# A change to a kernel

A Trainium2 kernel in Tile. Each change is traced through the code before it is run; then its result is given, and at the end why.

## The inputs

From the reference program:

~~~python
D_MODEL = 1024
BATCH = 1
SEQ = 1024
DEPTH = 2
N_MIXERS = 2
HEAD_DIM_A = 64
DIL_GROUPS = ((128, 1), (512, 4), (2048, 16))
HEADS_PER_GROUP_A = 6
N_HEADS_A = HEADS_PER_GROUP_A * len(DIL_GROUPS)
WIDTH_A = N_HEADS_A * HEAD_DIM_A
N_BUCKETS = 32
T5_MAX_DISTANCE = 1024
N_HEADS_B = 16
QK_NOPE_DIM = 64
QK_ROPE_DIM = 32
V_HEAD_DIM = 64
Q_LORA_RANK = 256
KV_LORA_RANK = 128
WIDTH_B = N_HEADS_B * V_HEAD_DIM
IN_B = Q_LORA_RANK + KV_LORA_RANK + QK_ROPE_DIM + WIDTH_B
ROPE_THETA = 10000.0
Q_BLOCK = 128
DEPTH_A = (DEPTH + N_MIXERS - 1) // N_MIXERS
DEPTH_B = DEPTH // N_MIXERS
DEEPNORM_ALPHA = (2.0 * DEPTH) ** 0.25
DEEPNORM_BETA = (8.0 * DEPTH) ** -0.25
LN_EPS = 1e-5
RMS_EPS = 1e-6
NEG_INF = -1e30
DA_HEADS = 4
DA_QK_DIM = 64
DA_V_DIM = 2 * DA_QK_DIM
DA_ROT_DIM = DA_QK_DIM // 4
ROPE_THETA_2 = 500000.0
RET_HEADS = 4
RET_QK_DIM = 32
RET_V_DIM = 2 * RET_QK_DIM
RET_THETA = 10000.0
RET_CHUNK = 128
POOL_GROUPS = 4
POOL_DIM = 64
IN_WIDTH = 2560
D_FF = 2816
def setup_inputs(seed=0):
    out = dict(first_inputs(seed))
    for name, value in second_inputs(seed + 1).items():
        if name != "x":
            out[name + "_2"] = value
    return out
def setup_inputs(seed=0):
    import zlib
    import numpy as np
    out = dict(_drawn_inputs(seed))
    spreads = {}
    factors = {'rel_bias': 8.0, 'ada_b': 8.0, 'b_q_norm': 8.0, 'b_w_uq': 7.866, 'b_kv_norm': 8.0}
    for name, (base, spread) in spreads.items():
        noise = np.random.default_rng([zlib.crc32(name.encode()), seed]).standard_normal(out[name].shape)
        drawn = base * np.exp(spread * noise) if base else spread * noise
        out[name] = __import__('jax').numpy.asarray(drawn.astype(out[name].dtype))
    for name, factor in factors.items():
        out[name] = (out[name] * factor).astype(out[name].dtype)
    return out
~~~

## The kernel

This version passes the check below. Parts that the changes do not touch are left out, as marked.

~~~python
import itertools
import math
from contextlib import ExitStack, contextmanager
import numpy as np
import concourse.bass as bass
import concourse.bacc as bacc
import concourse.tile as tile
from concourse import bass_utils, mybir
from concourse.masks import make_identity
F32 = mybir.dt.float32
F32R = mybir.dt.float32r
I32 = mybir.dt.int32
AF = mybir.ActivationFunctionType
OP = mybir.AluOpType
# ... lines 15 to 17 left out
P = 128
S = 1024
D = 1024
NT = 8
KT = 8
NEG = -1e30
WA = 1152
DILS = (1, 4, 16)
ALPHA = 4.0 ** 0.25
HB = 16
IN_B = 1440
DFF = 2816
NCT = DFF // P
def host_constants():
# ... lines 32 to 34 left out
    for g, dil in enumerate(DILS):
        for i in range(512):
            off = i - 255
            if abs(off) > 64:
                oh[32, g, i] = 1.0
                continue
# ... lines 41 to 86 left out
class UT:
    def __init__(self, k, name):
        self.hi = [k.ut.tile([P, 4, KT, P], F32R, tag=f"uh{h}", name=f"uh{h}_{name}") for h in range(2)]
        self.lo = [k.ut.tile([P, 4, KT, P], F32R, tag=f"ul{h}", name=f"ul{h}_{name}") for h in range(2)]
    def rhs(self, part, half, kt):
        return (self.hi if part == 0 else self.lo)[half][:, :, kt, :]
    def lhs(self, part, t, kt):
        return (self.hi if part == 0 else self.lo)[t // 4][:, t % 4, kt, :]
class Pools:
    def __init__(self, rest, tags):
        self.rest, self.tags = rest, tags
    def tile(self, shape, dtype, **kw):
        return self.tags.get(kw.get("tag"), self.rest).tile(shape, dtype, **kw)
class TagPool:
    def __init__(self, k, ctx, name, bufs, side):
        self.k, self.ctx, self.name, self.bufs, self.side, self.pools = k, ctx, name, bufs, side, {}
    def reserve(self, *tags):
        for t in tags:
            self.pools[t] = self.k.pool(self.ctx, f"{self.name}_{t}", bufs=self.bufs, side=self.side)
    def tile(self, shape, dtype, **kw):
        t = kw.get("tag") or kw["name"]
        if t.startswith("dconst"):
            return self.pools["dconst"].tile(shape, dtype, **kw)
        if t not in self.pools:
            self.reserve(t)
        return self.pools[t].tile(shape, dtype, **kw)
PASSES = ((1, 0), (0, 0), (0, 1))
class Kern:
    def __init__(self, nc, tc, ins, out):
# ... lines 116 to 118 left out
        self.pin = False
        self.ps = Pools(None, {})
    def mm(self, *args, **kw):
        ins = self.nc.tensor.matmul(*args, **kw)
        if self.pin:
            self.tc.keep_in_program_order(ins)
    def tr(self, *args):
        ins = self.nc.tensor.transpose(*args)
        if self.pin:
            self.tc.keep_in_program_order(ins)
    def nm(self, s):
        self.n += 1
        return f"{s}_{self.n}"
    def pool(self, ctx, name, bufs=1, space=None, side="left"):
        kw = {} if space is None else {"space": space}
# ... lines 134 to 136 left out
    def tags(self, ctx, name, bufs=1, side="left"):
# ... lines 138 to 142 left out
    def pp(self, tag, bufs, shape=None):
        return self.ps.tile(shape or [P, 512], F32, tag=tag, bufs=bufs, name=self.nm(tag))
    def raw(self, shape=None):
        return self.wr.tile(shape or [P, 1024], F32, tag="wr", bufs=5, name=self.nm("wr"))
    def split(self, hi, lo, src, scale=None):
        nc = self.nc
        if scale is None:
# ... lines 150 to 154 left out
    def wsplit(self, hi, lo, raw, eng=None, cut=1):
        self.nc.vector.tensor_copy(hi, raw)
        n = hi.shape[-1] // cut
        for c in range(cut):
            cs = slice(c * n, (c + 1) * n)
            (eng or self.nc.gpsimd).tensor_tensor(lo[..., cs], raw[..., cs], hi[..., cs].bitcast(F32), OP.subtract)
    def bcast_load(self, dst, row):
        self.nc.sync.dma_start(dst, row.partition_broadcast(P))
    def load_w(self, pool, w, c0, n, kts=KT, tag="w", bufs=None, dve=0, cut=1):
        nc = self.nc
        step = min(kts, max(1, 1024 // n))
        res = []
        kw = {} if bufs is None else {"bufs": bufs}
        for k0 in range(0, kts, step):
            m = min(step, kts - k0)
            r = self.raw([P, step, n])
            nc.sync.dma_start(r[:, :m], w[k0 * P:(k0 + m) * P, c0:c0 + n].rearrange("(k p) n -> p k n", p=P))
            hi = pool.tile([P, step, n], F32R, tag=tag + "h", name=self.nm(tag + "h"), **kw)
            lo = pool.tile([P, step, n], F32R, tag=tag + "l", name=self.nm(tag + "l"), **kw)
            eng = nc.vector if dve and (k0 // step) % dve == 0 else nc.gpsimd
            self.wsplit(hi[:, :m], lo[:, :m], r[:, :m], eng, cut)
            res += [(hi[:, j], lo[:, j]) for j in range(m)]
        return res
    def gemm_T(self, w, ut, out, cols=slice(0, P)):
# ... lines 179 to 190 stand in the diff
        for kt in range(kts):
            for a, b in PASSES:
                self.mm(ps, lhs(b, kt), w[kt][a][:, cols], start=(m == 0), stop=(m == 3 * kts - 1))
                m += 1
    def transposes(self, dst, src, n):
        for k in range(n):
            self.tr(dst[:, k], src[:, k * P:(k + 1) * P], self.ident)
    def to_T(self, src, ut, t):
        for h in range(2):
            ps = self.pp("t", 2, [P, 4, P])
            self.transposes(ps, src[:, h * 512:(h + 1) * 512], 4)
            ks = slice(h * 4, h * 4 + 4)
            self.split(ut.hi[t // 4][:, t % 4, ks], ut.lo[t // 4][:, t % 4, ks], ps)
    def rsqrt(self, y, v, pool, src=None, mul=1.0, eps=0.0):
        nc = self.nc
        t = pool.tile(list(v.shape), F32, tag="rs", bufs=4, name=self.nm("rs"))
        yi = y.bitcast(I32)
        if src is not None:
            nc.vector.tensor_scalar(v, src, mul, eps, OP.mult, OP.add)
        nc.vector.tensor_scalar(yi, v.bitcast(I32), 1, None, OP.arith_shift_right)
        if v.shape[-1] == 1 and len(v.shape) == 2:
            m = pool.tile(list(v.shape), F32, tag="rs2", bufs=4, name=self.nm("rs"))
            nc.vector.tensor_scalar(m, v, -0.5, None, OP.mult)
            nc.vector.tensor_scalar(yi, yi, -1, 0x5F3759DF, OP.mult, OP.add)
            for _ in range(3):
                nc.vector.scalar_tensor_tensor(t, y, y, m, OP.mult, OP.mult)
                nc.vector.scalar_tensor_tensor(y, t, 1.5, y, OP.add, OP.mult)
            return
        nc.vector.tensor_scalar(yi, yi, -1, 0x5F3759DF, OP.mult, OP.add)
        for _ in range(3):
            nc.vector.tensor_tensor(t, y, y, OP.mult)
            nc.vector.scalar_tensor_tensor(t, t, -0.5, v, OP.mult, OP.mult)
            nc.vector.scalar_tensor_tensor(y, t, 1.5, y, OP.add, OP.mult)
    def silu2(self, out, src, tmp):
        self.nc.scalar.activation(tmp, src, AF.Tanh, scale=0.5)
        self.nc.vector.scalar_tensor_tensor(out, tmp, 1.0, src, OP.add, OP.mult)
# ... lines 227 to 234 left out
    def setup(self, ctx):
# ... lines 236 to 238 left out
        self.ut = self.pool(ctx, "ut")
        self.dr = self.pool(ctx, "dram", space=DRAM)
        self.ident = self.cp.tile([P, P], F32, name="ident")
        make_identity(nc, self.ident)
        self.xs = [self.dr.tile([S, D], F32, name=f"xs{j}") for j in range(2)]
        self.modd = self.dr.tile([4, 1024], F32, name="modd")
    def transposed_columns(self, dst, rows_ap, nrow, pool):
        nc = self.nc
        t = pool.tile([nrow, P], F32, tag="tc", bufs=2, name=self.nm("tc"))
        nc.sync.dma_start(t, rows_ap)
        ps = self.pp("t", 2)
        self.tr(ps[:, :nrow], t, self.ident[:nrow, :nrow])
        nc.vector.tensor_copy(dst, ps[:, :nrow])
    def phase_A(self, x_in):
        nc, i = self.nc, self.i
        with ExitStack() as ctx:
            self.wp = self.tags(ctx, "wp", bufs=3)
            ut = UT(self, "a")
            cs = self.cp.tile([P, KT], F32, name="cs")
            tvd = self.dr.tile([18, 512], F32, name="tvd")
            tbd = self.dr.tile([18, P, 512], F32, name="tbd")
            with ExitStack() as c0:
                tp = self.tags(c0, "a0", side="right")
                self.psum(c0, "txm")
                c8 = tp.tile([P, KT], F32, name="c8")
                self.transposed_columns(c8, i["c"].rearrange("o (k p) -> (o k) p", p=P), KT, tp)
                self.silu2(cs, c8, cs)
                nc.vector.tensor_scalar(cs, cs, 0.5, None, OP.mult)
                xT = tp.tile([P, KT, S], F32, name="xT")
# ... lines 268 to 278 left out
                self.ones = self.cp.tile([P, 1], F32, name="ones")
                nc.vector.memset(self.ones, 1.0)
                mc = tp.tile([P, 16], F32, name="mc")
                self.transposed_columns(mc, i["ada_b"][0, 0:2048].rearrange("(k p) -> k p", p=P), 16, tp)
                nc.vector.tensor_scalar(mc[:, 8:], mc[:, 8:], 1.0, None, OP.add)
                cz = tp.tile([P, KT + 1, 256], F32, name="cz")
                nc.gpsimd.memset(cz, 0.0)
                for kt in range(KT + 1):
                    nc.gpsimd.tensor_copy(cz[:, kt, ::17], (cs[:, kt:kt + 1] if kt < KT else self.ones).to_broadcast([P, 16]))
                acc = tp.tile([P, 2, 1024], F32, name="acc")
                mp = self.pp("m", 1, [16, P])
                self.ready[0] = self.load_w(self.wp, i["a_w_in"][0], 0, P)
                def add_rows(j, kt, src, start=False, stop=False):
                    for q in range(8):
                        c = j * 8 + q
                        self.mm(mp, cz[:, kt, c * 16:c * 16 + 16], src[:, q * P:(q + 1) * P],
                                         start=start and c == 0, stop=stop and c == 15)
                KD = 6
                for kt in range(KT):
                    for j in range(2):
                        r = self.raw()
                        nc.sync.dma_start(r, i["ada_w"][0, kt * P:(kt + 1) * P, j * 1024:(j + 1) * 1024])
                        if kt >= KD:
                            add_rows(j, kt, r, kt == KD)
                        elif kt == 0:
                            nc.vector.tensor_scalar(acc[:, j], r, cs[:, 0:1], None, OP.mult)
                        else:
                            nc.vector.scalar_tensor_tensor(acc[:, j], r, cs[:, kt:kt + 1], acc[:, j], OP.mult, OP.add)
                for j in range(2):
                    add_rows(j, KT, acc[:, j], stop=True)
                row = tp.tile([16, P], F32, name="row")
                nc.vector.tensor_copy(row, mp)
                mt = self.pp("t", 2)
                self.tr(mt[:, :16], row, self.ident[:16, :16])
                nc.vector.tensor_tensor(mc, mc, mt[:, :16], OP.add)
                for kt in range(KT):
                    xm = tp.tile([P, S], F32, tag="xt", bufs=4, name=self.nm("xm"))
                    nc.vector.tensor_scalar(xm, xT[:, kt], mc[:, 8 + kt:9 + kt], mc[:, kt:kt + 1], OP.mult, OP.add)
                    for h in range(2):
                        hs = slice(h * 512, (h + 1) * 512)
# ... lines 319 to 328 left out
                tvs = []
                for g in range(3):
                    ps = self.pp("x", 4)
                    self.mm(ps[:6, :], rb[:, g * 6:(g + 1) * 6], oh[:, g, :], start=True, stop=True)
                    tvs.append(tp.tile([6, 512], F32, tag="tv", bufs=3, name=self.nm("tv")))
                    nc.vector.tensor_copy(tvs[g], ps[:6, :])
                for g in range(3):
                    nc.sync.dma_start(tvd[g * 6:(g + 1) * 6, :], tvs[g])
                    nc.sync.dma_start(tbd[g * 6:(g + 1) * 6],
                                      tvd[g * 6:(g + 1) * 6, None, :].to_broadcast([6, P, 512]))
            self.psum(ctx, "tg")
            c1 = ExitStack()
            self.psum(c1, "", "so")
            ag = self.tags(ctx, "ag")
            lp = Pools(self.tags(c1, "al", side="right"), {t: ag for t in ("sg", "wb", "xs", "o")})
            yT = self.dr.tile([WA, S], F32, name="yTa")
            std = self.dr.tile([3, S, 12], F32, name="std")
            wtd = self.dr.tile([3, 3, 2, S], F32, name="wtd")
            parts = [([3 * g + hp for g in range(3)], yT.rearrange("(g h p) n -> h g p n", g=3, p=P)[hp])
# ... lines 348 to 459 stand in the diff
        c0 = g * 384 + hp * P
        def perm(ap):
            return ap.rearrange("p (i d) -> p d i", d=dil)
        def flat(ap):
            return ap.rearrange("p (d i) -> p d i", d=dil)
        hl = S // dil // 2
        halves = [slice(0, hl), slice(hl, 2 * hl)]
        out = res[hp * 3 + g] = []
        def project(wc, evac):
# ... lines 469 to 477 stand in the diff
                out.append((t, None))
                copy = nc.scalar.copy if nme == "q" else nc.vector.tensor_copy
                yield from project(wc, lambda h, ps: copy(flat(t)[:, :, halves[h]], ps))
            else:
                hi = lp.tile([P, S], F32R, tag=nme + "h", bufs=2, name=self.nm(nme + "h"))
                lo = lp.tile([P, S], F32R, tag=nme + "l", bufs=2, name=self.nm(nme + "l"))
                out.append((hi, lo))
                yield from project(wc, lambda h, ps: self.split(flat(hi)[:, :, halves[h]], flat(lo)[:, :, halves[h]], ps))
        vt = lp.tile([P, S], F32, tag="vt", bufs=1, name=self.nm("vt"))
        yield from project(2 * WA, lambda h, ps: nc.scalar.copy(flat(vt)[:, :, halves[h]], ps))
        vh = lp.tile([P, NT, P], F32R, tag="vh", bufs=2, name=self.nm("vh"))
        vl = lp.tile([P, NT, P], F32R, tag="vl", bufs=2, name=self.nm("vl"))
        out.append((vh, vl))
        for h in range(2):
            tp = self.pp("t", 2, [P, 4, P])
            self.transposes(tp, vt[:, h * 512:(h + 1) * 512], 4)
            self.split(vh[:, h * 4:h * 4 + 4], vl[:, h * 4:h * 4 + 4], tp)
        yield
    def dil_batches(self, lp, hp, g, tbd, std, qkv, os):
# ... lines 497 to 499 left out
        def perm(ap):
            return ap.rearrange("p (i d) -> p d i", d=dil)
        def flat(ap):
            return ap.rearrange("p (d i) -> p d i", d=dil)
        o = os[hp, g] = lp.tile([P, S], F32, tag="o", bufs=3, name=self.nm("o"))
        class Head:
            def __init__(self, a):
                self.a, self.r0 = a, a * 64
                T = lp.tile([P, 384], F32, tag="T", bufs=2, name=kern.nm("T"))
                src = tbd[g * 6 + hp * 2 + a]
# ... lines 510 to 514 left out
                if g == 0:
                    bat.append((64, 128, [(0, 0, 64), (960, 896, 0)], [T[0:64, 128:256], T[0:64, 64:192]]))
                    for j0 in (1, 3, 5, 7):
                        js = [j for j in (j0, j0 + 1) if j < 8]
                        bat.append((128, 256, [(128 * j - 64, 128 * j - 128, 128 * j) for j in js], [T[:, 64:320]]))
                elif g == 1:
                    for qt in range(2):
                        bs = T[:, 128:384] if qt == 0 else T[:, 0:256]
                        for ph in (0, 2):
                            bat.append((128, 256, [(p * 256 + qt * P, p * 256, p * 256 + qt * P)
                                                   for p in (ph, ph + 1)], [bs]))
                else:
                    for j0 in (0, 4):
                        bat.append((128, 128, [(j * P, j * P, j * P) for j in range(j0, j0 + 4)], [T[:, 128:256]]))
# ... lines 529 to 532 left out
                self.jobs = []
                for n, b in enumerate(bat):
                    self.jobs.append(Job(self, col, n == len(bat) - 1, *b))
                    col += len(b[2])
            def finish(self):
# ... lines 538 to 542 left out
                else:
                    nc.scalar.mul(perm(orow), flat(ops[:64, :]), 0.5)
                for sidx, tl_ in ((0, nmx), (1, sm)):
                    c = a * 6 + g * 2 + sidx
                    dst = std[hp]
# ... lines 548 to 559 left out
        class Job:
# ... lines 561 to 563 left out
            def scores(self):
                rows, wd, tl, bias, col, hd = self.rows, self.wd, self.tl, self.bias, self.col, self.head
                (qh, ql), (kh, kl) = qkv[:2]
                rs = slice(hd.r0, hd.r0 + 64)
                nb = len(tl)
                sp = kern.pp("s", 2, [P, 512 // wd, wd])
                for j, (q0, k0, _) in enumerate(tl):
                    if g == 2:
                        kern.mm(sp[:rows, j, :], qh[rs, q0:q0 + rows], kh[rs, k0:k0 + wd], start=True, stop=True)
                    else:
                        for n, (x, y) in enumerate(((ql, kh), (qh, kh), (qh, kl))):
                            kern.mm(sp[:rows, j, :], x[rs, q0:q0 + rows], y[rs, k0:k0 + wd],
                                    start=(n == 0), stop=(n == 2))
                xs = self.xs = lp.tile([P, 512 // wd, wd], F32, tag="xs", bufs=3, name=kern.nm("xs"))
                if len(bias) == 1:
                    nc.vector.scalar_tensor_tensor(xs[:rows, :nb], sp[:rows, :nb], 0.125,
                                                   bias[0][:, None, :].to_broadcast([rows, nb, wd]),
                                                   OP.mult, OP.add)
                else:
                    for j in range(nb):
                        nc.vector.scalar_tensor_tensor(xs[:rows, j], sp[:rows, j], 0.125, bias[j],
                                                       OP.mult, OP.add)
                nc.vector.tensor_reduce(hd.nmx[:rows, col:col + nb], xs[:rows, :nb], AX.X, OP.max, negate=True)
                for j in range(nb):
                    nc.scalar.activation(xs[:rows, j], xs[:rows, j], AF.Exp, bias=hd.nmx[:rows, col + j:col + j + 1],
                                         accum_out=hd.sm[:rows, col + j:col + j + 1])
            def transpose(self):
                rows, nb, nblk = self.rows, len(self.tl), self.nblk
                tp = kern.pp("t", 2, [P, 4, P])
                for j in range(nb):
                    for b in range(nblk):
                        kern.tr(tp[:, j * nblk + b, :rows], self.xs[:rows, j, b * P:(b + 1) * P],
                                kern.ident[:rows, :rows])
                self.ph = lp.tile([P, 4, P], F32R, tag="pth", bufs=2, name=kern.nm("pth"))
                self.pl = lp.tile([P, 4, P], F32R, tag="ptl", bufs=2, name=kern.nm("ptl"))
                m = nb * nblk
                kern.split(self.ph[:, :m, :rows], self.pl[:, :m, :rows], tp[:, :m, :rows])
            def values(self):
                hd, rows, nblk = self.head, self.rows, self.nblk
                vh, vl = qkv[2]
                if hd.ops is None:
                    hd.ops = kern.pp("o", 1, [P, 1024])
                vs = slice(hd.r0, hd.r0 + 64)
                for j, (q0, k0, op) in enumerate(self.tl):
                    n = 0
                    for b in range(nblk):
                        kb = k0 // P + b
                        for x, y in ((vl, self.ph), (vh, self.ph), (vh, self.pl)):
                            kern.mm(hd.ops[:64, op:op + rows], x[:, kb, vs], y[:, j * nblk + b, :rows],
                                    start=(n == 0), stop=(n == 3 * nblk - 1))
                            n += 1
                if self.last:
                    hd.finish()
# ... lines 617 to 628 stand in the diff
        nc.scalar.activation(e, e, AF.Exp)
        for g in range(3):
            nc.vector.tensor_tensor(z[:, :, :, g], e[:, :, :, g], st[:, :, :, g, 1], OP.mult)
        nc.vector.tensor_reduce(zz, z, AX.X, OP.add)
        nc.vector.reciprocal(zz, zz)
        for g in range(3):
            nc.vector.tensor_tensor(z[:, :, :, g], e[:, :, :, g], zz, OP.mult)
        for g in range(3):
            for a in range(2):
                nc.sync.dma_start(wtd[hp, g, a, :].rearrange("(t p) -> p t", p=P), z[:, :, a, g])
    def rope_pairs(self, eng, a, b, cos, sin, pool, shp):
        t = [pool.tile(shp, F32, tag=f"rp{j}", bufs=2, name=self.nm("rp")) for j in range(4)]
        eng.tensor_tensor(t[0], a, cos, OP.mult)
        eng.tensor_tensor(t[1], b, sin, OP.mult)
        eng.tensor_tensor(t[3], a, sin, OP.mult)
        eng.tensor_tensor(t[2], b, cos, OP.mult)
        eng.tensor_tensor(a, t[0], t[1], OP.subtract)
        eng.tensor_tensor(b, t[2], t[3], OP.add)
    def phase_B(self, ut):
        nc, i = self.nc, self.i
        w_in = i["b_w_in"][0]
        sgd = self.dr.tile([1024, S], F32, name="sgd")
        yT = self.dr.tile([1024, S], F32, name="yTb")
        rd = self.dr.tile([HB, S], F32, name="rdb")
        with ExitStack() as ctx:
# ... lines 654 to 656 left out
            lat = [rp.tile([P, 3, S], F32R, name=self.nm("lat")) for _ in range(2)]
            kbuf = [[kp.tile([96, S], F32R, name=self.nm("kb")) for _ in range(2)] for _ in range(4)]
            rope = kp.tile([P, NT, 2, 16], F32, name="rope32")
            nc.sync.dma_start(rope, i["k_rope32"])
            with ExitStack() as c1:
                gp = self.tags(c1, "b1g", bufs=2)
                c0 = ExitStack()
                lp = self.tags(c0, "b1", side="right")
# ... lines 665 to 668 left out
                w = self.load_w(lp, w_in, 0, 416, tag="wb", bufs=4)
                for t in range(NT):
                    ps = self.pp("n", 2)
                    self.gemm_N(ps[:, :416], w, slice(0, 416), lambda b, kt: ut.lhs(b, t, kt))
# ... lines 673 to 676 left out
                    for j, (a, n) in enumerate(((0, 256), (256, 128))):
                        nc.scalar.activation(junk[:, :n], ps[:, a:a + n], AF.Square, accum_out=ss[:, j:j + 1])
                        nc.vector.tensor_scalar(ss[:, j:j + 1], ss[:, j:j + 1], 1.0 / n, 1e-6, OP.mult, OP.add)
                    self.rsqrt(rr, ss, lp)
                    for j, (a, n) in enumerate(((0, 256), (256, 128))):
# ... lines 682 to 688 left out
                    self.tr(tp[:32, 3, :], c[:, 384:416], self.ident)
                    ts = slice(t * P, (t + 1) * P)
                    self.split(lat[0][:, :, ts], lat[1][:, :, ts], tp[:, :3])
                    self.split(kbuf[0][0][64:96, ts], kbuf[0][1][64:96, ts], tp[:32, 3])
                c0.close()
                for j in range(8):
                    ps = [self.pp("g", 4) for _ in range(2)]
                    self.gemm_T(self.load_w(gp, w_in, 416 + j * P, P), ut, ps)
                    sg = gp.tile([P, S], F32, tag="sg", bufs=1, name=self.nm("sg"))
                    for h in range(2):
                        th = gp.tile([P, 512], F32, tag="th", bufs=2, name=self.nm("th"))
                        self.silu2(sg[:, h * 512:(h + 1) * 512], ps[h], th)
                    nc.sync.dma_start(sgd[j * P:(j + 1) * P, :], sg)
# ... lines 702 to 704 left out
            yb = yT.rearrange("(k p) n -> k p n", p=P)
# ... lines 706 to 710 left out
            with ExitStack() as c2:
                tail = self.mla_heads(c2, cr, lat, kbuf, rope, sgd, yT, rd, begin_tail)
        return self.tail_finish(ct, tail, parts[1:], i["b_w_out"][0], self.xs[0], 1)
    def mla_heads(self, ctx, cr, lat, kbuf, rope, sgd, yT, rd, begin_tail):
        nc, i = self.nc, self.i
        lp = self.tags(ctx, "b2")
# ... lines 717 to 721 left out
        def quad_w(qd):
            wq = self.load_w(qp_, w_uq, qd * 384, 384, 2, tag="wq", dve=qd == 0)
            qr = qp_.tile([P, NT, 4, 96], F32, tag="qr", bufs=1, name=self.nm("qr"))
            r = self.raw([P, 4, 2, 64])
# ... lines 726 to 731 left out
        def quad_q(qd, t, ps):
            qr, _, _, wq = quad[qd]
            self.gemm_N(ps[:, :384], wq, slice(0, 384), lambda b, kt: lat[b][:, kt, t * P:(t + 1) * P], 2)
# ... lines 735 to 738 left out
        def quad_v(qd, t, ps):
            _, wv, vt, _ = quad[qd]
            ps = ps[:, :256].rearrange("p (h e) -> p h e", h=4)
            for n, (a, b) in enumerate(PASSES):
                self.mm(ps, lat[b][:, 2, t * P:(t + 1) * P], wv[a][:, 1], start=(n == 0), stop=(n == 2))
            self.split(vt[:, t, :, 0:64], vt[:, t, :, 64:128], ps)
        def pair_k(qd, pr, half):
            wv = quad[qd][1]
            hs = slice(half * 512, (half + 1) * 512)
            ps = self.pp("g", 1)
            for n, (a, b) in enumerate(PASSES):
                self.mm(ps, wv[a][:, 0, pr * 2:pr * 2 + 2], lat[b][:, 2, hs], start=(n == 0), stop=(n == 2))
# ... lines 751 to 753 left out
        def pair_o(j):
            sg = lp.tile([P, S], F32, tag="sgb", bufs=1, name=self.nm("sg"))
            nc.sync.dma_start(sg, sgd[j * P:(j + 1) * P, :])
            pair[j] = (sg, lp.tile([P, S], F32, tag="ob", bufs=2, name=self.nm("o")))
        def head_qT(head, h):
# ... lines 759 to 762 left out
            for t in range(4):
                self.tr(ps[:96, t, :], quad[head // 4][0][:, h * 4 + t, head % 4, :], self.ident)
            self.split(qh[:, h * 4:h * 4 + 4], ql[:, h * 4:h * 4 + 4], ps[:96], scale)
        stats, probs, outs, vps = {}, {}, {}, {}
        def scores(n):
# ... lines 768 to 773 left out
            for half in range(2):
                hs = slice(half * 512, (half + 1) * 512)
                for m, (x, y) in enumerate(((ql, kh), (qh, kh), (qh, kl))):
                    self.mm(sp[:, hs], x[:, t, :], y[:, hs], start=(m == 0), stop=(m == 2))
# ... lines 778 to 782 left out
        def transpose(n):
            qp = n // 2
            if n % 2 == 0:
                outs[qp] = self.ut.tile([P, 2, KT, 256], F32R, tag=("uh0", "ul0")[qp % 2], name=self.nm("pt"))
            pt, pe = outs[qp], probs.pop(n)
            qs = slice(n % 2 * P, (n % 2 + 1) * P)
            for h in range(2):
                tp = self.pp("t", 2, [P, 4, P])
                self.transposes(tp, pe[:, h * 512:(h + 1) * 512], 4)
                ks = slice(h * 4, h * 4 + 4)
                self.split(pt[:, 0, ks, qs], pt[:, 1, ks, qs], tp)
        def values(qp, part):
# ... lines 795 to 797 left out
            if part == 0:
                vps[0] = self.pp("v", 1)[:, :256]
            ps = vps[0]
            for k in range(part * 4, part * 4 + 4):
                if k == 0:
                    self.mm(ps, vt[:, k, hq, :], pt[:, 0, k, :], start=True, stop=False)
                self.mm(ps[:64], vt[:, k, hq, 0:64], pt[:, 1, k, :], start=False, stop=False)
                if k:
                    self.mm(ps, vt[:, k, hq, :], pt[:, 0, k, :], start=False, stop=(k == KT - 1))
            if part == 0:
# ... lines 808 to 810 left out
            qs = slice(qp % 4 * 256, (qp % 4 + 1) * 256)
            nc.vector.tensor_tensor(o[a * 64:(a + 1) * 64, qs], ps[:64], tmp, OP.add)
        def finish(head):
            sm = stats.pop(head)
# ... lines 815 to 817 left out
            if head % 2:
                j = head // 2
                sg, o = pair.pop(j)
                rb = self.raw()
                for b in range(2):
                    nc.sync.dma_start(rb[b * 64:(b + 1) * 64, :], rd[j * 2 + b].partition_broadcast(64))
                nc.gpsimd.tensor_tensor(sg, sg, rb, OP.mult)
                nc.gpsimd.tensor_tensor(o, o, sg, OP.mult)
                nc.sync.dma_start(yT[j * P:(j + 1) * P, :], o)
# ... lines 827 to 834 left out
        self.pin = True
        for n in range(NQ + 4):
# ... lines 837 to 843 left out
            more = head + 2 < HB and qd * 4 + 4 < HB
            if more and s == 0:
                quad_w(qd + 1)
            if more and 1 <= s < 9:
# ... lines 848 to 850 left out
            if more and 0 <= s < 8:
# ... lines 852 to 860 left out
            if more and s in (9, 10):
                pair_k(qd + 1, 0, s - 9)
            if more and s in (11, 12):
# ... lines 864 to 866 left out
        self.pin = False
        return tail
    def tail_weights(self, pool, w_out, kts, gate, eng):
        nc = self.nc
        w = {}
        for n, kt in enumerate(kts):
            r = self.raw()
            nc.sync.dma_start(r, w_out[kt * P:(kt + 1) * P, :])
            eng.tensor_tensor(r, r, gate, OP.mult)
            w[kt] = [pool.tile([P, D], F32R, tag="wo", bufs=2 * len(kts), name=self.nm("wo")) for _ in range(2)]
            self.wsplit(w[kt][0], w[kt][1], r, nc.vector if n % 2 and eng is nc.vector else None)
        return w
    def tail_begin(self, ctx, parts, w_out, layer, eng):
        pool = self.tags(ctx, "fe", side="right")
        if layer == 0:
            self.psum(ctx, "", "y")
        gate = self.raw()
        self.bcast_load(gate, self.modd[0] if layer == 0 else self.modd[3])
        w = self.tail_weights(pool, w_out, [k for ks, _ in parts for k in ks], gate, eng)
        return pool, gate, w, parts
    def tail_finish(self, ctx, early, late, w_out, x_res, layer):
        nc, i = self.nc, self.i
        ut = UT(self, f"n{layer}")
        xd = self.xs[layer]
        ep, gate, w, first = early
        with ctx:
            lp = self.tags(ctx, "ft")
            self.psum(ctx, "t", "y" if layer else "")
            w.update(self.tail_weights(lp, w_out, [k for ks, _ in late for k in ks], gate, nc.vector))
            kts = len(w)
            gb = lp.tile([P, 4 - layer, D], F32, name=self.nm("gb"))
            self.bcast_load(gb[:, 0], i["ln_g"][layer])
            self.bcast_load(gb[:, 1], i["ln_b"][layer])
            if layer == 0:
                self.bcast_load(gb[:, 2], self.modd[2])
                self.bcast_load(gb[:, 3], self.modd[1])
                tmp = lp.tile([P, D], F32, tag="z", bufs=1, name=self.nm("z"))
                nc.vector.tensor_tensor(tmp, gb[:, 1], gb[:, 2], OP.mult)
                nc.vector.tensor_tensor(gb[:, 3], gb[:, 3], tmp, OP.add)
# ... lines 906 to 908 left out
            for t in range(NT):
                xt = self.raw()
# ... lines 911 to 913 left out
                for pool, parts in ((ep, first), (lp, late)):
                    m = sum(len(ks) for ks, _ in parts)
                    b = 2 if pool is ep else 1
# ... lines 917 to 920 left out
                    for ks, rows in parts:
                        m = slice(c, c + len(ks))
                        nc.sync.dma_start(yr[:, m], rows[:, :, t * P:(t + 1) * P].rearrange("k p n -> p k n"))
                        nc.scalar.copy(yh[:, m], yr[:, m])
                        eng = nc.gpsimd if pool is ep and layer else nc.vector
                        eng.tensor_tensor(yl[:, m], yr[:, m], yh[:, m].bitcast(F32), OP.subtract)
                        for kt in ks:
                            for a, b in PASSES:
                                for h in range(2):
                                    hs = slice(h * 512, (h + 1) * 512)
                                    self.mm(ps[:, hs], (yh, yl)[b][:, c], w[kt][a][:, hs],
                                                     start=(n == 0), stop=(n == 3 * kts - 1))
# ... lines 933 to 935 left out
                nc.vector.scalar_tensor_tensor(z, xt, ALPHA, ps, OP.mult, OP.add)
                st = lp.tile([P, 2, 6], F32, tag="bn", bufs=2, name=self.nm("bn"))
                for h in range(2):
                    nc.vector.bn_stats(st[:, h, :], z[:, h * 512:(h + 1) * 512])
                mv = lp.tile([P, 2], F32, tag="mv", bufs=2, name=self.nm("mv"))
                nc.vector.bn_aggr(mv, st)
# ... lines 942 to 944 left out
                if layer == 0:
# ... lines 946 to 950 left out
                if layer == 0:
                    nc.vector.tensor_tensor(u, z, gb[:, 2], OP.mult)
                    nc.vector.tensor_tensor(u, u, gb[:, 3], OP.add)
                    nc.gpsimd.tensor_tensor(xt, z, gb[:, 0], OP.mult)
                    nc.gpsimd.tensor_tensor(xt, xt, gb[:, 1], OP.add)
                else:
                    nc.vector.tensor_tensor(xt, z, gb[:, 0], OP.mult)
                    nc.vector.tensor_tensor(xt, xt, gb[:, 1], OP.add)
# ... lines 959 to 963 left out
    def phase_mix(self, l, ut, x_res):
        nc, i = self.nc, self.i
        w_in = i["w_in_2"][l]
        mixd = self.dr.tile([S, 1024], F32, name=f"mixd{l}")
        with ExitStack() as ctx:
            cw = ExitStack()
            wn = self.tags(cw, "wn", side="right")
            dp = self.tags(ctx, "dae")
            dp.reserve("dv0", "dv1", "dc", "rp0", "rp1", "rp2", "rp3", "dconst")
            self.psum(cw, "tg")
            c1 = ExitStack()
            self.psum(c1, "", "xsv")
            self.retention(self.tags(c1, "rt"), dp, wn, l, ut, w_in, mixd)
# ... lines 977 to 980 left out
            def begin_tail():
                w = self.load_w(wn, i["w_out_2"][l, 512:], 0, 1024, 3, bufs=3, cut=4)
                y0 = self.raw([P, 2, 512])
                nc.sync.dma_start(y0, mixd[:2 * P, 512:].rearrange("(t p) n -> p t n", p=P))
                raws = {}
                for kt in (7, 0):
                    raws[kt] = self.raw()
                    nc.sync.dma_start(raws[kt], i["w_out_2"][l, kt * P:(kt + 1) * P])
                return w, y0, raws, []
            def more_tail(early, t):
                _, y0, _, ys = early
# ... lines 992 to 995 left out
                ys.append((yy[:, 0], yy[:, 1]))
            early = self.diff_attention(dp, wn, l, ut, w_in, mixd, late_pool, begin_tail, more_tail)
        return self.mix_tail(cw, early, l, mixd, x_res)
    def pool_mixer(self, lp, us, pooled, sums, l, mixd):
# ... lines 1000 to 1009 left out
        for ti in range(2):
# ... lines 1011 to 1013 left out
            for j, w_ in enumerate((1, 2) if ti == 0 else (1, 2, 4, 8)):
                r0 = 64 if w_ == (2, 8)[ti] else 0
                nx = sums[:, ti, j % 2]
                nc.vector.tensor_tensor(nx[r0:, w_:], cur[r0:, w_:], cur[r0:, :S - w_], OP.add)
                nc.vector.tensor_copy(nx[r0:, :w_], cur[r0:, :w_])
                lev.append(nx)
                cur = nx
            po = pooled[:, ti]
            for h, sm in ((0, lev[-2]), (1, lev[-1])):
                rs = slice(h * 64, (h + 1) * 64)
# ... lines 1024 to 1035 left out
    def retention(self, lp, dp, wn, l, ut, w_in, mixd):
# ... lines 1037 to 1042 left out
        sg = lp.tile([P, NT, 256], F32, name="rsg")
# ... lines 1044 to 1071 left out
        for half in range(2):
# ... lines 1073 to 1079 left out
        for t in range(NT):
            th = lp.tile([P, 256], F32, tag="rth", bufs=2, name=self.nm("rth"))
# ... lines 1082 to 1096 left out
        for t in range(NT):
# ... lines 1098 to 1130 left out
            st = lp.tile([P, 4, 6], F32, tag="rbn", bufs=2, name=self.nm("rbn"))
# ... lines 1132 to 1147 left out
    def diff_attention(self, dp, wn, l, ut, w_in, mixd, late_pool, begin_tail, more_tail):
# ... lines 1149 to 1178 left out
        lp = late_pool()
        wq, raw_qk, qs, ks, ex, pt, oas = {}, {}, {}, {}, {}, {}, {}
        def load_qk(h):
            wq[h] = []
            for k0 in (0, 4):
                r = self.raw([P, 4, 256])
                for j in range(2):
                    c0 = j * 512 + h * P
# ... lines 1187 to 1222 left out
        def scores(n, m):
            h, t = divmod(n, NT)
            W = (t + 1) * P
# ... lines 1226 to 1232 left out
            for c0 in range(0, W, 512):
                c1 = min(W, c0 + 512)
                cs = slice(c0, c1)
# ... lines 1236 to 1240 left out
            es.append(lp.tile([P, S], F32, tag=f"de{m}", bufs=3 - 2 * m, name=self.nm("de")))
            nc.scalar.activation(es[m][:, :W], sp[:, :W], AF.Exp, bias=nm, accum_out=sm[:, m:m + 1])
            if m:
                nc.vector.reciprocal(rs[:, 0:2], sm)
                nc.vector.scalar_tensor_tensor(rs[:, 2:3], sm[:, 0:1], rs[:, 1:2], lam[:, 0:1], OP.mult, OP.mult)
                for c0 in range(0, W, 512):
                    cs = slice(c0, min(W, c0 + 512))
# ... lines 1248 to 1290 left out
        self.pin = True
# ... lines 1292 to 1314 left out
        self.pin = False
# ... lines 1316 to 1328 left out
    def mix_tail(self, ctx, early, l, mixd, x_res):
        nc, i = self.nc, self.i
        ut = UT(self, f"m{l}")
        w_early, _, raws, ys = early
        xd = self.dr.tile([S, D], F32, name=f"xm{l}")
        with ctx:
# ... lines 1335 to 1356 left out
            def product(ps, t, h):
                y = yy.pop((t, h))
                n = 0
                for kt in range(4 * h, 4 * h + 4):
                    for a, b in PASSES:
                        for c in range(2):
                            cs = slice(c * 512, (c + 1) * 512)
# ... lines 1364 to 1395 left out
    def phase_mlp(self, l, ut, x_res, last):
        nc, i = self.nc, self.i
        G = 2
        w_up, w_dn = i["w_up_2"][l], i["w_down_2"][l]
        xd = None if last else self.dr.tile([S, D], F32, name=f"xf{l}")
        with ExitStack() as ctx:
            self.wp = self.tags(ctx, "wpm", bufs=4, side="right")
            lp = self.tags(ctx, "ml")
            cw = self.cw[l]
            self.psum(ctx, "t", "g")
            y = lp.tile([P, NT, D], F32, tag="y", name=self.nm("yacc"))
            groups = [(g, G) for g in range(0, NCT - 4, G)] + [(NCT - 4, 4)]
            for g0, G in groups:
# ... lines 1409 to 1432 left out
                for t in range(NT):
                    for h in range(2):
                        cs = slice(h * 512, (h + 1) * 512)
# ... lines 1436 to 1491 left out
        ut, xd = k.phase_A(ins["x"][0])
# ... lines 1493 to 1495 left out
        ut, xd = k.phase_B(ut)
# ... lines 1497 to 1517 left out
~~~

## The check

Each version is built for the chip and then run in the instruction-level simulator with its race detector on. The run must end, and the outputs must be finite and agree with the reference within bounds. A version can fail by a data race, a semaphore race, a deadlock, NaN or inf, wrong values, a read of memory that it has not written, or a refusal by the build. The simulator fills memory that was never written with NaN and refuses most reads of bytes that still belong to an earlier tile. Tile gives a tile its slot at its first write; tiles of one tag take their slots in the order in which the code first writes them, while other ready work may be reordered; a deadlock over slots is found when the kernel is built.

## Change 1, to the kernel above

~~~diff
--- before.py
+++ after.py
@@ -179,12 +179,11 @@
         nc = self.nc
         for half in range(2):
             self.gemm_T_half(w, ut, half, out[half], cols)
-    def gemm_T_half(self, w, ut, half, ps, cols=slice(0, P)):
-        n = 0
-        for kt in range(KT):
-            for a, b in PASSES:
-                self.mm(ps, w[kt][a][:, cols], ut.rhs(b, half, kt), start=(n == 0), stop=(n == 3 * KT - 1))
-                n += 1
+    def gemm_T_half(self, w, ut, half, ps, cols=slice(0, P), kts=range(KT)):
+        for kt in kts:
+            for n, (a, b) in enumerate(PASSES):
+                self.mm(ps, w[kt][a][:, cols], ut.rhs(b, half, kt), start=(kt == 0 and n == 0),
+                        stop=(kt == KT - 1 and n == 2))
     def gemm_N(self, ps, w, cols, lhs, kts=KT):
         nc = self.nc
         m = 0
@@ -348,112 +347,120 @@
                      for hp in range(3)]
             w_in = i["a_w_in"][0]
             groups = [(hp, g) for hp in range(3) for g in range(3)]
-            qkv = {}
-            fills = {j: self.dil_project(lp, ut, w_in, *groups[j], qkv) for j in range(9)}
+            qkv, os = {}, {}
+            fills = [self.dil_project(lp, ut, w_in, *grp, qkv) for grp in groups]
+            sgs = {}
+            gates = {grp: self.dil_gate(lp, ut, w_in, *grp, sgs) for grp in groups}
+            self.pin = True
             for _ in fills[0]:
                 pass
-            mods = {0: (0, 2), 1: (1, 0), 2: (1, 1), 4: (1, 2)}
-            conv = self.load_conv(lp)
-            self.pin = True
-            os, pend = {}, []
-            def step(job):
+            mods = self.mod_jobs(lp, cs, ((0, 2), (1, 0), (1, 1), (1, 2)))
+            more, pend = [], []
+            def fill(n):
+                while n and more:
+                    if next(more[0], self) is self:
+                        more.pop(0)
+                    else:
+                        n -= 1
+            def step(job, n):
                 if job:
                     job.scores()
                 if pend:
                     pend[0].transpose()
-                yield
+                fill(n)
                 if pend:
                     pend.pop().values()
                 if job:
                     pend.append(job)
             for j, (hp, g) in enumerate(groups):
                 jobs = self.dil_batches(lp, hp, g, tbd, std, qkv[j], os)
-                more = [fills[j + 1]] if j < 8 else []
+                pieces = 12
                 if hp and g == 0:
-                    more = [self.dil_gate(lp, ut, w_in, hp - 1, gg, os, wtd, yT) for gg in range(3)] + more
-                if j == 3:
-                    more.append(conv)
-                steps = {0: 7, 1: 7, 2: 7, 3: 21, 6: 13}.get(j, 7 if j < 8 else 0)
-                more = itertools.chain(*more)
+                    for gg in range(3):
+                        more += [gates[hp - 1, gg], self.dil_product(lp, hp - 1, gg, sgs, os, wtd, yT)]
+                        pieces += 5
+                more += [fills[j + 1]] if j < 8 else [gates[2, 0], gates[2, 1]]
                 done = 0
-                acc = self.mod_sum(lp, cs, *mods[j]) if j in mods else None
                 for m, job in enumerate(jobs):
+                    n = pieces * (m + 1) // len(jobs) - done
                     if m == 0 and hp and g == 0:
-                        for _ in step(job):
-                            pass
+                        step(job, 0)
                         self.dil_weights(lp, hp - 1, std, wtd)
-                        continue
-                    for _ in step(job):
-                        while done * len(jobs) < steps * (m + 1):
-                            next(more, None)
-                            done += 1
-                for _ in more:
-                    pass
-                if acc is not None:
-                    self.mod_row(lp, acc, *mods[j])
-            for _ in step(None):
-                pass
+                        fill(n)
+                    else:
+                        step(job, n)
+                    done += n
+                    next(mods, None)
+                if j < 8:
+                    fill(100)
+            step(None, 0)
             self.dil_weights(lp, 2, std, wtd)
             self.pin = False
             c1.close()
             ct = ExitStack()
             tail = self.tail_begin(ct, parts[:2], i["a_w_out"][0], 0, nc.vector)
             for g in range(3):
-                for _ in self.dil_gate(lp, ut, w_in, 2, g, os, wtd, yT):
+                for _ in itertools.chain(gates[2, g], self.dil_product(lp, 2, g, sgs, os, wtd, yT)):
                     pass
         return self.tail_finish(ct, tail, parts[2:], i["a_w_out"][0], x_in, 0)
-    def dil_gate(self, lp, ut, w_in, hp, g, os, wtd, yT):
+    def dil_gate(self, lp, ut, w_in, hp, g, sgs):
+        w = self.load_w(self.wp, w_in, 3 * WA + g * 384 + hp * P, P)
+        ps = [self.pp("g", 2) for _ in range(2)]
+        sg = sgs[hp, g] = lp.tile([P, S], F32, tag="sg", bufs=2, name=self.nm("sg"))
+        for h in range(2):
+            for k0 in (0, 4):
+                self.gemm_T_half(w, ut, h, ps[h], kts=range(k0, k0 + 4))
+                if k0:
+                    th = lp.tile([P, 512], F32, tag="xs", bufs=3, name=self.nm("th"))
+                    self.silu2(sg[:, h * 512:(h + 1) * 512], ps[h], th)
+                yield
+    def dil_product(self, lp, hp, g, sgs, os, wtd, yT):
         nc = self.nc
-        c0 = g * 384 + hp * P
-        w = self.load_w(self.wp, w_in, 3 * WA + c0, P)
-        ps = [self.pp("g", 2) for _ in range(2)]
-        sg = lp.tile([P, S], F32, tag="sg", bufs=2, name=self.nm("sg"))
-        for h in range(2):
-            self.gemm_T_half(w, ut, h, ps[h])
-            th = lp.tile([P, 512], F32, tag="xs", bufs=3, name=self.nm("th"))
-            self.silu2(sg[:, h * 512:(h + 1) * 512], ps[h], th)
-            yield
+        sg = sgs[hp, g]
         wb = lp.tile([P, S], F32, tag="wb", bufs=1, name=self.nm("wb"))
         for a in range(2):
             nc.sync.dma_start(wb[a * 64:(a + 1) * 64, :], wtd[hp, g, a, :].partition_broadcast(64))
         nc.vector.tensor_tensor(sg, sg, wb, OP.mult)
         nc.gpsimd.tensor_tensor(sg, sg, os[hp, g], OP.mult)
+        c0 = g * 384 + hp * P
         nc.sync.dma_start(yT[c0:c0 + P, :], sg)
-    def load_conv(self, lp):
-        i = self.i
+        yield
+    def mod_jobs(self, lp, cs, jobs):
+        nc, i = self.nc, self.i
+        for slot, (layer, part) in enumerate(jobs):
+            acc = lp.tile([P, 1024], F32, tag="macc", name=self.nm("macc"))
+            for kt in range(KT):
+                r = self.raw()
+                nc.sync.dma_start(r, i["ada_w"][layer, kt * P:(kt + 1) * P, part * 1024:(part + 1) * 1024])
+                if kt == 0:
+                    nc.vector.tensor_scalar(acc, r, cs[:, 0:1], None, OP.mult)
+                else:
+                    nc.vector.scalar_tensor_tensor(acc, r, cs[:, kt:kt + 1], acc, OP.mult, OP.add)
+                yield
+            yield
+            ab = self.raw([1, 1024])
+            nc.sync.dma_start(ab, i["ada_b"][layer, None, part * 1024:(part + 1) * 1024])
+            for q in range(2):
+                qs = slice(q * 512, (q + 1) * 512)
+                ps = self.pp("t", 2)
+                self.mm(ps[:1], self.ones, acc[:, qs], start=True, stop=True)
+                if part == 1:
+                    nc.vector.scalar_tensor_tensor(ab[:, qs], ps[:1], 1.0, ab[:, qs], OP.add, OP.add)
+                else:
+                    nc.vector.tensor_tensor(ab[:, qs], ps[:1], ab[:, qs], OP.add)
+            nc.sync.dma_start(self.modd[slot, None, :], ab)
         self.cw = []
         for l in range(2):
             cw = self.cp.tile([P, 4, 2 * NCT], F32, name=f"cw{l}")
             self.cw.append(cw)
             for j in range(4):
                 row = i["conv_w_2"][l, j] if j < 3 else i["conv_b_2"][l]
-                self.transposed_columns(cw[:, j], row.rearrange("(c p) -> c p", p=P), 2 * NCT, lp)
+                t = self.raw([2 * NCT, P])
+                nc.sync.dma_start(t, row.rearrange("(c p) -> c p", p=P))
                 yield
-    def mod_sum(self, lp, cs, layer, part):
-        nc, i = self.nc, self.i
-        acc = lp.tile([P, 1024], F32, tag="wb", bufs=1, name=self.nm("macc"))
-        for kt in range(KT):
-            r = self.raw()
-            nc.sync.dma_start(r, i["ada_w"][layer, kt * P:(kt + 1) * P, part * 1024:(part + 1) * 1024])
-            if kt == 0:
-                nc.vector.tensor_scalar(acc, r, cs[:, 0:1], None, OP.mult)
-            else:
-                nc.vector.scalar_tensor_tensor(acc, r, cs[:, kt:kt + 1], acc, OP.mult, OP.add)
-        return acc
-    def mod_row(self, lp, acc, layer, part):
-        nc, i = self.nc, self.i
-        ab = lp.tile([1, 1024], F32, tag="sg", bufs=2, name=self.nm("mab"))
-        nc.sync.dma_start(ab, i["ada_b"][layer, None, part * 1024:(part + 1) * 1024])
-        for q in range(2):
-            qs = slice(q * 512, (q + 1) * 512)
-            ps = self.pp("t", 2)
-            self.mm(ps[:1], self.ones, acc[:, qs], start=True, stop=True)
-            if part == 1:
-                nc.vector.scalar_tensor_tensor(ab[:, qs], ps[:1], 1.0, ab[:, qs], OP.add, OP.add)
-            else:
-                nc.vector.tensor_tensor(ab[:, qs], ps[:1], ab[:, qs], OP.add)
-        slot = {(0, 2): 0, (1, 0): 1, (1, 1): 2, (1, 2): 3}[(layer, part)]
-        nc.sync.dma_start(self.modd[slot, None, :], ab)
+                ps = self.pp("t", 2)
+                self.tr(ps[:, :2 * NCT], t, self.ident[:2 * NCT, :2 * NCT])
+                nc.vector.tensor_copy(cw[:, j], ps[:, :2 * NCT])
     def dil_project(self, lp, ut, w_in, hp, g, res):
         nc = self.nc
         dil = DILS[g]
@@ -469,9 +476,11 @@
             w = self.ready.pop(wc + c0, None) or self.load_w(self.wp, w_in, wc + c0, P)
             for h in range(2):
                 ps = self.pp("g", 2)
-                self.gemm_T_half(w, ut, h, ps)
-                evac(h, perm(ps))
-                yield
+                for k0 in (0, 4):
+                    self.gemm_T_half(w, ut, h, ps, kts=range(k0, k0 + 4))
+                    if k0:
+                        evac(h, perm(ps))
+                    yield
         for nme, wc in (("q", 0), ("k", WA)):
             if g == 2:
                 t = lp.tile([P, S], F32, tag=nme + "h", bufs=2, name=self.nm(nme + "f"))
@@ -617,12 +626,11 @@
         return [job for a in range(2) for job in Head(a).jobs]
     def dil_weights(self, lp, hp, std, wtd):
         nc = self.nc
-        st = lp.tile([P, NT, 2, 3, 2], F32, tag="st", bufs=1, name=self.nm("st"))
+        wb = lp.tile([P, S], F32, tag="wb", bufs=1, name=self.nm("st"))
+        st = wb[:, 0:96].rearrange("p (t a g s) -> p t a g s", t=NT, a=2, g=3)
         nc.sync.dma_start(st, std[hp].rearrange("(t p) (a g s) -> p t a g s", p=P, a=2, g=3))
-        mn = lp.tile([P, NT, 2], F32, tag="st1", bufs=1, name=self.nm("st1"))
-        e = lp.tile([P, NT, 2, 3], F32, tag="st2", bufs=1, name=self.nm("st2"))
-        z = lp.tile([P, NT, 2, 3], F32, tag="st3", bufs=1, name=self.nm("st3"))
-        zz = lp.tile([P, NT, 2], F32, tag="st4", bufs=1, name=self.nm("st4"))
+        mn, zz = (wb[:, c:c + 16].rearrange("p (t a) -> p t a", a=2) for c in (96, 112))
+        e, z = (wb[:, c:c + 48].rearrange("p (t a g) -> p t a g", a=2, g=3) for c in (128, 176))
         nc.vector.tensor_reduce(mn, st[:, :, :, :, 0], AX.X, OP.min)
         for g in range(3):
             nc.vector.tensor_tensor(e[:, :, :, g], mn, st[:, :, :, g, 0], OP.subtract)
~~~

### Trace

1. The diff, hunk by hunk.
 - `gemm_T_half` takes `kts`; start and stop now depend on `kt`. PSUM tag "g".
 - The phase A driver: `fills` and `gates` generators, `mods`, `fill`, `step(job, n)`; `self.pin` is set earlier.
 - `dil_gate` is split into gate (tags "g", "sg", "xs") and `dil_product` ("wb", "sg", DRAM `yT`).
 - `mod_jobs` replaces `mod_sum`, `mod_row` and `load_conv`: new tag "macc", raw tiles for `ab` and `t`, PSUM "t", `modd`, `self.cw`.
 - `project` yields twice per half.
 - `dil_weights` packs st, mn, zz, e and z into one "wb" tile.

2. `gemm_T_half`. Trips with `kts=range(0, 4)`: start at kt 0, n 0, no stop. Then `range(4, 8)`: no start, stop at kt 7, n 2. The full default gives the same 24 matmuls as before. Between the halves a yield lets other matmuls run. Could one of their start flags clear the bits of the open group? The Trainium skill's PSUM page says a first matmul clears its whole 2 KiB bank on the quadrants it writes. The "g" tile is [P, 512] fp32, one full bank, and scores, transposes, values and mod rows use tags "s", "t" and "o". Different banks, so the open sum survives. The evacuation stands behind `if k0:`, after kt 7.

3. PSUM "g" with two slots. `dil_gate` makes two tiles at once, but slots come at the first write. `fill` draws only from `more[0]` and pops it when exhausted, so a projection and a gate never interleave. In the gate, ps[0] is read by `silu2` before ps[1] is written. No more than two live.

4. The generator accounting. `next(more[0], self) is self` pops an exhausted generator without counting. A projection yields 3 × 4 + 1 = 13 against `pieces = 12`; the remainder is taken by `fill(100)` for j < 8, so `qkv[j]` is complete before `dil_batches` reads it at the next j. At j = 8 there are 4 jobs and cumulative n of 3, 6, 9, 12 against 8 yields of `gates[2, 0]` and `gates[2, 1]`; both finish. The later `itertools.chain` finds them empty and goes to the product; `gates[2, 2]` starts there.

5. Tag "o" (3 slots). At j = 3 the tile `os[1, 0]` needs the slot of `os[0, 0]`, freed by `dil_product(0, 0)`. Is the product in code before the first write in `finish`? pieces = 27 over 10 jobs (5 per head at g = 0), cumulative 2, 5, 8, 10, 13, 16. Four yields of the gate plus one of the product make piece 5, reached at m = 1. Head 0's last job is m = 4, and its `values` comes at the end of step m = 5. The product is earlier; j = 6 has the same numbers. At j = 4 and 5 all products are behind `fill(100)`.

6. Tag "sg" (2 slots). In j = 3 each gate is followed by its product, so one or two are live. At j = 8 two gates stay live until after the loop; then product (2, 0) reads and stores its sg before `gates[2, 2]` writes a third. "sg", "wb", "xs" and "o" come from `ag` on `ctx`, so `c1.close()` does not end them.

7. Tag "xs" (3 slots). In a step: the current job's xs, the previous job's xs (last read by `transpose`, before `fill`), and th. At most three, and th is consumed inside `silu2`. Closed.

8. Double-buffered q, k, v. The last job of j−1 still owes `values` in step m = 0 of j, after `fill(n)`. Could the fill overwrite its vh? vh of j+1 goes into the slot of j−1, but it is written at piece 13, while n at m = 0 is at most 3 (j = 2, 5). q of j+1 may be written there; j−1's scores are all issued by then. Code order therefore contains no wait on a later reader.

9. `dil_weights` in one tile. st is 8·2·3·2 = 96 columns at 0; mn 96–111; zz 112–127; e 128–175; z 176–223. The counts 16 and 48 match the views and do not overlap. st is written by the DMA, mn by the reduce, e by three subtracts before Exp, z by products, zz by the reduce: nothing unwritten is read. At hp > 0, g = 0, `step(job, 0)` first runs the pending `values` with its `finish`, so `std` has been issued before `dil_weights` reads it. "wb" has one slot: the z stores end the tile before `dil_product` writes wb, and wtd's stores precede its loads in code.

10. `mod_jobs` count. Each slot yields 8 + 1 = 9, four slots 36, the conv rows 8: 44 yields, with the last transpose at the 45th `next`. Jobs per hp are 10 + 8 + 4 = 22, 66 in all, one `next` each, including the m = 0 branch. So modd and `self.cw` are complete, and `tail_begin` reads `modd[0]` later. Slots 0 to 3 map to (0,2), (1,0), (1,1), (1,2), the removed dictionary.

11. `mod_jobs` buffers. macc has one slot; the next one is written after the two matmuls on the old. `ab` is a [1, 1024] raw, loaded then updated in place. `t` is a [44, 128] raw held over one yield; before its transpose the other code takes a load or two of raws, below the five slots, and each is consumed at once. `self.tr` gives [128, 44] in "t" with a 44 × 44 identity. Matching shapes.

12. The earlier `self.pin`. It adds only fills[0]'s matmuls and transposes to the ordered stream, in code order. Every wait found above points backwards in code, so a pinned TensorE order does not close a cycle.

13. Space. Per partition, in bytes: ut 65536; raw 5 × 4096 = 20480; wp 24576; ag 8192 + 4096 + 6144 + 12288 = 30720; al: q and k 32768, vt 4096, vh and vl 16384, T 3072, pth and ptl 8192, macc 4096 = 68608. Sum 209920; ident 512 and cw 1408 make 211840. The SBUF page gives about 208 KiB usable, so about 1,000 bytes remain for cs, ones, nmx, sm and whatever the omitted lines allocate. Removed: st tags 896 and "tc" 1024; added 4096; net +2176. The nmx and sm tiles hold at most 9 columns at g = 0, tens of bytes each. The omitted lines decide the rest; the printed lines fit, narrowly.

14. Weighing. No race, cycle or unwritten read was found. The riskiest new access is the `os[1, 0]` slot against `dil_product(0, 0)`, closed by `pieces += 5`, which puts the product at m = 1. The remaining risk is space, where the printed sum lies under the limit by about 1 KiB. The forecast is a pass, with a build refusal as the main alternative.

Verdict before the run: it passes the check (chance of passing: 77 in 100).

### Result

The version passed the check.

## Why change 1 passed

A near version produced NaN or inf:

~~~text
NonfiniteError: wtd_475 has 65536 nan elements, 100%
~~~

From that version to this one:

~~~diff
--- before.py
+++ after.py
@@ -350,5 +350,6 @@
             qkv, os = {}, {}
             fills = [self.dil_project(lp, ut, w_in, *grp, qkv) for grp in groups]
-            gates = {grp: self.dil_gate(lp, ut, w_in, *grp, os, wtd, yT) for grp in groups}
+            sgs = {}
+            gates = {grp: self.dil_gate(lp, ut, w_in, *grp, sgs) for grp in groups}
             self.pin = True
             for _ in fills[0]:
@@ -374,7 +375,10 @@
             for j, (hp, g) in enumerate(groups):
                 jobs = self.dil_batches(lp, hp, g, tbd, std, qkv[j], os)
-                more += [gates[hp - 1, gg] for gg in range(3)] if hp and g == 0 else []
+                pieces = 12
+                if hp and g == 0:
+                    for gg in range(3):
+                        more += [gates[hp - 1, gg], self.dil_product(lp, hp - 1, gg, sgs, os, wtd, yT)]
+                        pieces += 5
                 more += [fills[j + 1]] if j < 8 else [gates[2, 0], gates[2, 1]]
-                pieces = 4 * len(more) + 9 * (j < 8)
                 done = 0
                 for m, job in enumerate(jobs):
@@ -397,13 +401,11 @@
             tail = self.tail_begin(ct, parts[:2], i["a_w_out"][0], 0, nc.vector)
             for g in range(3):
-                for _ in gates[2, g]:
+                for _ in itertools.chain(gates[2, g], self.dil_product(lp, 2, g, sgs, os, wtd, yT)):
                     pass
         return self.tail_finish(ct, tail, parts[2:], i["a_w_out"][0], x_in, 0)
-    def dil_gate(self, lp, ut, w_in, hp, g, os, wtd, yT):
-        nc = self.nc
-        c0 = g * 384 + hp * P
-        w = self.load_w(self.wp, w_in, 3 * WA + c0, P)
+    def dil_gate(self, lp, ut, w_in, hp, g, sgs):
+        w = self.load_w(self.wp, w_in, 3 * WA + g * 384 + hp * P, P)
         ps = [self.pp("g", 2) for _ in range(2)]
-        sg = lp.tile([P, S], F32, tag="sg", bufs=2, name=self.nm("sg"))
+        sg = sgs[hp, g] = lp.tile([P, S], F32, tag="sg", bufs=2, name=self.nm("sg"))
         for h in range(2):
             for k0 in (0, 4):
@@ -413,4 +415,7 @@
                     self.silu2(sg[:, h * 512:(h + 1) * 512], ps[h], th)
                 yield
+    def dil_product(self, lp, hp, g, sgs, os, wtd, yT):
+        nc = self.nc
+        sg = sgs[hp, g]
         wb = lp.tile([P, S], F32, tag="wb", bufs=1, name=self.nm("wb"))
         for a in range(2):
@@ -418,5 +423,7 @@
         nc.vector.tensor_tensor(sg, sg, wb, OP.mult)
         nc.gpsimd.tensor_tensor(sg, sg, os[hp, g], OP.mult)
+        c0 = g * 384 + hp * P
         nc.sync.dma_start(yT[c0:c0 + P, :], sg)
+        yield
     def mod_jobs(self, lp, cs, jobs):
         nc, i = self.nc, self.i
~~~

The fragile place is group j = 8. There `more` holds `gates[2, 0]` and `gates[2, 1]`, while `self.dil_weights(lp, 2, std, wtd)`, the only writer of `wtd[2]`, follows the loop. In the passing version `dil_gate` ends after its four yields with only `sg` computed. The load of `wtd` stands in `dil_product`, first pulled for hp 2 by `itertools.chain(gates[2, g], self.dil_product(...))`, after those weights.

In the near version the product was the end of the `dil_gate` generator, behind its last yield. At j = 8, `pieces = 4 * len(more) + 9 * (j < 8)` is 8. Four pulls drain the yields of `gates[2, 0]`; the next pull runs its product and loads `wtd[2, 0]` before anything wrote it. The message fits: 65536 elements is 64 × 1024, one `partition_broadcast(64)` load of a row, and it was 100% NaN. Tile orders a read after the writes that precede it in code, so it could not repair a read issued first.

In the loop's groups with hp 1 and 2 the products of hp - 1 are safe because `step(job, 0)` and `self.dil_weights(lp, hp - 1, std, wtd)` run before `fill(n)`. The deciding rules come from the code, and from the check's statement that unwritten memory holds NaN.

On a chip. No chip run of this version is shown, and a pass in the simulator leaves that open.

The trace in hindsight. The forecast was right. Steps 4 and 9 carried it: step 4 has `gates[2, 0]` and `gates[2, 1]` drained at j = 8 and only their products left after the loop, and step 9 closes with "wtd's stores precede its loads in code". Neither says outright that `wtd[2]` is still unwritten during j = 8, and step 14 ranked the `os[1, 0]` slot first instead. The counts recompute: 13 yields, 66 jobs, 45 pulls, 211840 bytes. Step 13 rested partly on left-out lines; the result settles that space sufficed in the build, and that the slot order in steps 5 and 6 closes no cycle.

To carry over. When work is moved into a generator pulled early, check what the code after its last yield reads: the pull that exhausts it runs that code, so each such read needs its writer issued before that pull.
